# A change to a kernel

A Trainium2 kernel in Tile for eight cores. Each change is traced through the code before it is run; then its result is given, and at the end why.

## The inputs

From the reference program:

~~~python
D_MODEL = 1024
BATCH = 1
SEQ = 512
DEPTH = 2
D_MIX = D_MODEL
CA = D_MIX // 2
A_GROUPS = 8
CONV_WIDTH = 31
CB = D_MIX // 2
GB = 4
DB = CB // GB
CHUNK = 128
N_HEADS = 16
HEAD_DIM = D_MIX // N_HEADS
Q_BLOCK = 128
D_FF = 2816
N_EVEN = (DEPTH + 1) // 2
N_ODD = DEPTH // 2
EPS = 1e-6
kernel_name = "hybrid_conv_gmlp_stickbreaking_macaron"
_drawn_inputs = setup_float32
def setup_float32(seed: int = 0) -> dict:
    key = jax.random.key(0)
    ks = iter(jax.random.split(key, 32))
    f32 = jnp.float32
    def nrm(shape, fan_in):
        return jax.random.normal(next(ks), shape, f32) * (fan_in ** -0.5)
    def gain(shape):
        return 1.0 + 0.02 * jax.random.normal(next(ks), shape, f32)
    def bias(shape, s=0.02):
        return s * jax.random.normal(next(ks), shape, f32)
    return {
        "x": jax.random.normal(next(ks), (BATCH, SEQ, D_MODEL), f32),
        "g_ffn1": gain((DEPTH, D_MODEL)),
        "w_ffn1_gate": nrm((DEPTH, D_MODEL, D_FF), D_MODEL),
        "w_ffn1_up": nrm((DEPTH, D_MODEL, D_FF), D_MODEL),
        "w_ffn1_down": nrm((DEPTH, D_FF, D_MODEL), D_FF),
        "g_mix": gain((DEPTH, D_MODEL)),
        "w_in_ab": nrm((N_EVEN, D_MODEL, 2 * CA + 2 * CB), D_MODEL),
        "conv_w": nrm((N_EVEN, CONV_WIDTH, CA), CONV_WIDTH),
        "conv_b": bias((N_EVEN, CA)),
        "ln_a_g": gain((N_EVEN, CA)),
        "ln_a_b": bias((N_EVEN, CA)),
        "ln_v_g": gain((N_EVEN, GB, DB)),
        "ln_v_b": bias((N_EVEN, GB, DB)),
        "sp_w": nrm((N_EVEN, GB, CHUNK, CHUNK), CHUNK),
        "sp_b": 1.0 + bias((N_EVEN, GB, CHUNK), 0.1),
        "w_out_ab": nrm((N_EVEN, CA + CB, D_MODEL), CA + CB),
        "w_qkv": nrm((N_ODD, D_MODEL, 3 * D_MIX), D_MODEL),
        "w_o": nrm((N_ODD, D_MIX, D_MODEL), D_MIX),
        "g_ffn2": gain((DEPTH, D_MODEL)),
        "w_ffn2_gate": nrm((DEPTH, D_MODEL, D_FF), D_MODEL),
        "w_ffn2_up": nrm((DEPTH, D_MODEL, D_FF), D_MODEL),
        "w_ffn2_down": nrm((DEPTH, D_FF, D_MODEL), D_FF),
        "g_final": gain((D_MODEL,)),
    }
def setup_float32(seed=0):
    import zlib
    import numpy as np
    out = dict(_drawn_inputs(seed))
    spreads = {}
    factors = {'g_ffn1': 4.817,
     'g_mix': 2.753,
     'conv_b': 3.974,
     'ln_a_g': 7.214,
     'ln_a_b': 7.502,
     'ln_v_g': 7.275,
     'ln_v_b': 7.749,
     'g_ffn2': 6.987,
     'g_final': 2.824}
    for name, (base, spread) in spreads.items():
        noise = np.random.default_rng([zlib.crc32(name.encode()), seed]).standard_normal(out[name].shape)
        drawn = base * np.exp(spread * noise) if base else spread * noise
        out[name] = __import__('jax').numpy.asarray(drawn.astype(out[name].dtype))
    for name, factor in factors.items():
        out[name] = (out[name] * factor).astype(out[name].dtype)
    return out
def setup_inputs():
    return {k: jnp.asarray(v).astype(jnp.bfloat16) for k, v in setup_float32(0).items()}
~~~

## The kernel

This version passes the check below.

~~~python
from concourse import mybir
import concourse.bass as bass
from concourse.masks import make_identity
G = [list(range(8))]
BF = mybir.dt.bfloat16
F32 = mybir.dt.float32
ACT = mybir.ActivationFunctionType
ALU = mybir.AluOpType
AX = mybir.AxisListType
EPS = 1e-6
ALL8 = ("core_a", "core_b", "hbm")
def input_shard_spec():
    spec = {}
    for n in ("ffn1", "ffn2"):
        spec[f"w_{n}_gate"] = (None, None, ALL8)
        spec[f"w_{n}_up"] = (None, None, ALL8)
        spec[f"w_{n}_down"] = (None, ALL8, None)
    spec["conv_w"] = (None, None, ALL8)
    spec["conv_b"] = (None, ALL8)
    spec["ln_a_g"] = (None, ALL8)
    spec["ln_a_b"] = (None, ALL8)
    spec["ln_v_g"] = (None, ("core_a", "core_b"), "hbm")
    spec["ln_v_b"] = (None, ("core_a", "core_b"), "hbm")
    spec["sp_w"] = (None, ("core_a", "core_b"), None, None)
    spec["sp_b"] = (None, ("core_a", "core_b"), None)
    spec["w_o"] = (None, ALL8, None)
    return spec
def kernel(tc, ins, outs):
    nc = tc.nc
    out = outs[0]
    from contextlib import ExitStack
    ctx = ExitStack()
    with ctx:
        const = ctx.enter_context(tc.sbuf_pool(name="const", bufs=1))
        wp = ctx.enter_context(tc.sbuf_pool(name="wp", bufs=1))
        hp = ctx.enter_context(tc.sbuf_pool(name="hp", bufs=2))
        work = ctx.enter_context(tc.sbuf_pool(name="work", bufs=2))
        psm = ctx.enter_context(tc.psum_pool(name="psm", bufs=6))
        pst = ctx.enter_context(tc.psum_pool(name="pst", bufs=2))
        pid = nc.sync.partition_id()
        E_ = mybir.EngineType
        ctx.enter_context(tc.manual_schedule(engines={E_.PE, E_.Activation, E_.DVE, E_.Pool, E_.SP}))
        W = {}
        flat = {}
        queue = []
        def later(o, i):
            queue.append((o, i))
        def ffn_weights(n, l):
            t = wp.tile([128, 8704], BF, name=f"w_{n}_{l}")
            flat[n, l] = t
            g = t[:, 0:2816].rearrange("p (k f) -> p k f", k=8)
            u = t[:, 2816:5632].rearrange("p (k f) -> p k f", k=8)
            d = t[:, 5632:8704].rearrange("p (k f) -> p k f", k=3)
            W[n, l] = (g, u, d)
            gs = ins[f"w_{n}_gate"][l].rearrange("(k p) f -> p k f", p=128)
            us = ins[f"w_{n}_up"][l].rearrange("(k p) f -> p k f", p=128)
            ds_ = ins[f"w_{n}_down"][l]
            for q in range(2):
                later(g[:, 4 * q:4 * q + 4], gs[:, 4 * q:4 * q + 4])
                later(u[:, 4 * q:4 * q + 4], us[:, 4 * q:4 * q + 4])
            for q in range(3):
                w = min(128, 352 - 128 * q)
                later(d[0:w, q], ds_[128 * q:128 * q + w])
        def issue(n=1, after=None):
            for _ in range(min(n, len(queue))):
                o, i = queue.pop(0)
                dma = nc.sync.dma_start(out=o, in_=i)
                if after is not None:
                    tc.add_manual_dep(dma.ins, after.ins.name, mybir.DependencyInfo(mybir.DependencyClass.Sync, mybir.DependencyReason.DATA), reason="pace loads")
        warm = const.tile([128, 1], F32, name="warm")
        nc.vector.memset(warm[:], 0.0)
        nc.scalar.activation(warm[:], warm[:], ACT.Silu)
        vrowa = const.tile([16, 128], BF, name="vrowa")
        nc.scalar.dma_start(out=vrowa[:], in_=ins["g_ffn1"][:, :].rearrange("l (k p) -> (l k) p", p=128))
        xt = [const.tile([128, 1024], BF, name=f"xt{i}") for i in range(4)]
        def load_x(i):
            nc.sync.dma_start(out=xt[i][:], in_=ins["x"][0, i * 128:(i + 1) * 128, :])
        load_x(0)
        load_x(1)
        ffn_weights("ffn1", 0)
        issue(4)
        load_x(2)
        load_x(3)
        issue(3)
        xrow = const.tile([64, 1024], BF, name="xrow")
        for c in range(2):
            nc.sync.dma_start(out=xrow[32 * c:32 * c + 32], in_=ins["x"][0, bass.ds(pid * 32 + 256 * c, 32), :])
        vrow = const.tile([64, 128], BF, name="vrow")
        nc.vector.memset(vrow[:], 0.0)
        cbrow = const.tile([1, 64], BF, name="cbrow")
        spw = const.tile([128, 128], BF, name="spw")
        spb = const.tile([1, 128], BF, name="spb")
        lvg = const.tile([128, 64], BF, name="lvg")
        lvb = const.tile([128, 64], BF, name="lvb")
        def small_loads():
            nc.gpsimd.dma_start(out=vrow[0:16], in_=ins["g_mix"][:, :].rearrange("l (k p) -> (l k) p", p=128))
            nc.gpsimd.dma_start(out=vrow[16:32], in_=ins["g_ffn2"][:, :].rearrange("l (k p) -> (l k) p", p=128))
            nc.gpsimd.dma_start(out=vrow[32:40], in_=ins["g_final"][:].rearrange("(k p) -> k p", p=128))
            nc.gpsimd.dma_start(out=vrow[41:42, 0:64], in_=ins["ln_a_g"][:, :])
            nc.gpsimd.dma_start(out=vrow[42:43, 0:64], in_=ins["ln_a_b"][:, :])
            nc.gpsimd.dma_start(out=vrow[48:63, :], in_=ins["conv_w"][0, 0:30, :].rearrange("(k j) c -> k (j c)", j=2))
            nc.gpsimd.dma_start(out=vrow[63:64, 0:64], in_=ins["conv_w"][0, 30:31, :])
            nc.gpsimd.dma_start(out=cbrow[:], in_=ins["conv_b"][:, :])
            nc.gpsimd.dma_start(out=spw[:], in_=ins["sp_w"][0, 0])
            nc.gpsimd.dma_start(out=spb[:], in_=ins["sp_b"][0])
            nc.gpsimd.dma_start(out=lvg[:], in_=ins["ln_v_g"][0].to_broadcast([128, 64]))
            nc.gpsimd.dma_start(out=lvb[:], in_=ins["ln_v_b"][0].to_broadcast([128, 64]))
        win = wp.tile([128, 8, 320], BF, name="win")
        wi = ins["w_in_ab"][0].rearrange("(k p) f -> p k f", p=128)
        sib = nc.s_assert_within(pid + 1 - (pid % 2) * 2, 0, 7)
        for j, off in enumerate((pid * 64, pid * 64 + 512, pid * 64 + 1024, pid * 64 + 1536, sib * 64 + 1536)):
            later(win[:, :, 64 * j:64 * j + 64], wi[:, :, bass.ds(off, 64)])
        wout = wp.tile([128, 1024], BF, name="wout")
        for j in range(2):
            later(wout[64 * j:64 * j + 64], ins["w_out_ab"][0, bass.ds(pid * 64 + 512 * j, 64), :])
        ffn_weights("ffn2", 0)
        ffn_weights("ffn1", 1)
        wqkv = wp.tile([128, 8, 384], BF, name="wqkv")
        wq = ins["w_qkv"][0].rearrange("(k p) f -> p k f", p=128)
        for j in range(3):
            for q in range(2):
                later(wqkv[:, 4 * q:4 * q + 4, 128 * j:128 * j + 128], wq[:, 4 * q:4 * q + 4, bass.ds(pid * 128 + 1024 * j, 128)])
        wo = wp.tile([128, 1024], BF, name="wo")
        later(wo[:], ins["w_o"][0])
        ffn_weights("ffn2", 1)
        ones = const.tile([128, 128], BF, name="ones")
        nc.vector.memset(ones[:], 1.0)
        ident = const.tile([128, 128], BF, name="ident")
        make_identity(nc, ident[:])
        mhalf = const.tile([128, 2], F32, name="mhalf")
        nc.vector.memset(mhalf[:], -0.5)
        onesd = const.tile([128, 128], BF, name="onesd")
        nc.vector.memset(onesd[:], 1.0 / 1024.0)
        nones = const.tile([128, 128], BF, name="nones")
        nc.vector.memset(nones[:], -1.0)
        negm = const.tile([128, 128], BF, name="negm")
        nc.vector.memset(negm[:], 0.0)
        ntri = const.tile([128, 128], BF, name="ntri")
        identf = const.tile([32, 32], F32, name="identf")
        nc.vector.tensor_copy(out=identf[:], in_=ident[0:32, 0:32])
        apad = const.tile([128, 544], BF, name="apad")
        wps_ = psm.tile([128, 128], F32, name="mm", tag="mm")
        for i in range(22):
            nc.tensor.matmul(wps_[:], ones[:], ones[:], start=True, stop=True)
        veca = const.tile([128, 16], F32, name="veca")
        vps = pst.tile([128, 16], BF, name="st", tag="st")
        nc.tensor.transpose(vps[:], vrowa[:], ident[0:16, 0:16])
        nc.vector.tensor_copy(out=veca[:], in_=vps[:])
        for i in range(12):
            nc.tensor.matmul(wps_[:], ones[:], ones[:], start=True, stop=True)
        vec = const.tile([128, 64], F32, name="vec")
        gcol = {("ffn1", 0): veca[:, 0:8], ("ffn1", 1): veca[:, 8:16], ("mix", 0): vec[:, 0:8], ("mix", 1): vec[:, 8:16],
                ("ffn2", 0): vec[:, 16:24], ("ffn2", 1): vec[:, 24:32], "final": vec[:, 32:40]}
        lag, lab = vec[0:64, 41:42], vec[0:64, 42:43]
        dconv = const.tile([128, 16, 64], BF, name="dconv")
        wsT = const.tile([128, 128], BF, name="wsT")
        hT = [None, None]
        def first_norm(c):
            h = [hp.tile([128, 8, 4, 32], BF, name=f"h{c}{q}", tag=f"h{c}{q}") for q in range(2)]
            hT[c] = (h, None)
            dgs = []
            for j in range(2):
                x = xt[2 * c + j]
                rs = work.tile([128, 1], F32, name="rs0")
                if c == 0:
                    sq = work.tile([128, 1024], BF, name="sqx", bufs=1)
                    ss = work.tile([128, 1], F32, name="ss0")
                    nc.scalar.activation(sq[:], x[:], ACT.Square, accum_out=ss[:])
                    nc.vector.tensor_scalar(out=rs[:], in0=ss[:], scalar1=1.0 / 1024.0, scalar2=EPS, op0=ALU.mult, op1=ALU.add)
                else:
                    bst = work.tile([128, 2, 6], F32, name="bst0")
                    for i in range(2):
                        nc.vector.bn_stats(out=bst[:, i, :], in_=x[:, 512 * i:512 * i + 512])
                    mv = work.tile([128, 2], F32, name="bmv0")
                    nc.vector.bn_aggr(out=mv[:], in_=bst[:])
                    m2 = work.tile([128, 1], F32, name="m20")
                    nc.vector.scalar_tensor_tensor(out=m2[:], in0=mv[:, 0:1], scalar=mv[:, 0:1], in1=mv[:, 1:2], op0=ALU.mult, op1=ALU.add)
                    nc.vector.tensor_scalar_add(out=rs[:], in0=m2[:], scalar1=EPS)
                nc.gpsimd.tensor_tensor(out=rs[:], in0=rs[:], in1=mhalf[:, 0:1], op=ALU.pow)
                dgs.append(rs)
            yield
            g = gcol["ffn1", 0]
            for j in range(2):
                x = xt[2 * c + j]
                dg = work.tile([128, 128], BF, name="dg")
                nc.vector.tensor_scalar_mul(out=dg[:], in0=ident[:], scalar1=dgs[j][:])
                for q in range(2):
                    tp = psm.tile([128, 4, 128], F32, name="mm", tag="mm")
                    for k in range(4):
                        kk = 4 * q + k
                        nc.tensor.matmul(tp[:, k, :], x[:, kk * 128:(kk + 1) * 128], dg[:], start=(k == 0), stop=(k == 3), skip_group_check=True)
                    if q == 0:
                        nc.vector.tensor_tensor(out=h[q][:, 4 * j:4 * j + 4], in0=tp[:].rearrange("p k (r t) -> p r k t", t=32),
                                                in1=g[:, 0:4].unsqueeze(1).unsqueeze(3).to_broadcast([128, 4, 4, 32]), op=ALU.mult)
                    else:
                        for k in range(4):
                            nc.scalar.activation(h[q][:, 4 * j:4 * j + 4, k, :], tp[:, k, :].rearrange("p (r t) -> p r t", t=32), ACT.Copy, scale=g[:, 4 + k:5 + k])
                if j == 0:
                    yield
            yield
        xo = [const.tile([128, 8, 32], F32, name=f"xo{c}") for c in range(2)]
        def own_x():
            xps = psm.tile([128, 8, 64], BF, name="mm", tag="mm")
            for k in range(8):
                nc.tensor.transpose(xps[:, k, :], xrow[:, k * 128:(k + 1) * 128], ident[0:64, 0:64])
            for c in range(2):
                nc.vector.tensor_copy(out=xo[c][:], in_=xps[:, :, 32 * c:32 * c + 32])
        def more_constants():
            nc.gpsimd.memset(apad[:], 0.0)
            vps = pst.tile([128, 64], BF, name="st", tag="st")
            nc.tensor.transpose(vps[:], vrow[:], ident[0:64, 0:64])
            nc.vector.tensor_copy(out=vec[:], in_=vps[:])
            id2 = const.tile([128, 64], F32, name="id2")
            nc.vector.tensor_add(out=id2[:], in0=ident[:, 0:64], in1=ident[:, 64:128])
            nc.vector.tensor_scalar_mul(out=id2[:], in0=id2[:], scalar1=0.5)
            nc.gpsimd.tensor_tensor(out=dconv[:], in0=id2[:].unsqueeze(1).to_broadcast([128, 16, 64]),
                                    in1=vec[:, 48:64].unsqueeze(2).to_broadcast([128, 16, 64]), op=ALU.mult)
            wps = pst.tile([128, 128], BF, name="st", tag="st")
            nc.tensor.transpose(wps[:], spw[:], ident[:])
            nc.vector.tensor_copy(out=wsT[:], in_=wps[:])
            nc.gpsimd.affine_select(out=wsT[:], in_=wsT[:], compare_op=ALU.is_ge, fill=0.0, base=0,
                                    pattern=[[1, 128]], channel_multiplier=-1)
            nc.gpsimd.affine_select(out=ntri[:], in_=nones[:], compare_op=ALU.is_ge, fill=0.0, base=0,
                                    pattern=[[-1, 128]], channel_multiplier=1)
            nc.gpsimd.affine_select(out=negm[:], in_=negm[:], compare_op=ALU.is_gt, fill=-30000.0, base=0,
                                    pattern=[[1, 128]], channel_multiplier=-1)
        ownr = [None, None]
        def preload(func):
            nc.scalar.activation(warm[:], warm[:], func)
        def rhs_of(h, k):
            return h[k // 4][:, :, k % 4, :]
        def norm_steps(c, stage_recv, scale, gkey, own_r, on_pe, busy_act):
            x = xo[c]
            g = gcol[gkey]
            final = gkey == "final"
            sqs = []
            state = {}
            gather = ExitStack()
            def open_gather(outs, stream):
                state["cc"] = gather.enter_context(tc.collective(replica_groups=G, shared_outs=outs, sems=len(outs), stream=stream))
            def send(i, dst, src, every):
                cc = state["cc"]
                inc = cc.remote_dma_broadcast_einops(dst, src, remote_sem=cc.sems[i], repeat="R P F -> S P R F")
                cc.wait_inc(cc.sems[i], inc, acquire=[every])
            if final:
                xgs = []
            else:
                h = [hp.tile([128, 8, 4, 32], BF, name=f"h{c}{q}", tag=f"h{c}{q}") for q in range(2)]
                r = hp.tile([128, 8, 32], F32, name=f"r{c}", tag=f"r{c}")
            def piece(q):
                if q == 0 and not final:
                    open_gather([h[0][:], h[1][:], r[:]], f"ag{c}")
                xq = x[:, 4 * q:4 * q + 4, :]
                if on_pe:
                    ps = psm.tile([128, 128], F32, name="mm", tag="mm")
                    for R in range(8):
                        nc.tensor.matmul(ps[:], ident[:], stage_recv[q][:, R, :], start=(R == 0), stop=(R == 7))
                    red = ps[:].rearrange("p (m t) -> p m t", t=32)
                else:
                    rt = work.tile([128, 4, 32], F32, name=f"red{c}")
                    nc.vector.tensor_reduce(out=rt[:].rearrange("p m t -> p (m t)"), in_=stage_recv[q][:].rearrange("p r f -> p f r"), axis=AX.X, op=ALU.add)
                    red = rt[:]
                if own_r is None:
                    nc.vector.scalar_tensor_tensor(out=xq, in0=red, scalar=scale, in1=xq, op0=ALU.mult, op1=ALU.add)
                else:
                    rr = work.tile([128, 4, 32], F32, name=f"rr{c}")
                    nc.vector.scalar_tensor_tensor(out=rr[:], in0=red, scalar=scale, in1=own_r.unsqueeze(1).to_broadcast([128, 4, 32]), op0=ALU.mult, op1=ALU.mult)
                    nc.vector.tensor_tensor(out=xq, in0=rr[:], in1=xq, op=ALU.add)
                xg = work.tile([128, 4, 32], BF, name=f"xg{c}")
                nc.vector.tensor_tensor(out=xg[:], in0=xq, in1=g[:, 4 * q:4 * q + 4].unsqueeze(2).to_broadcast([128, 4, 32]), op=ALU.mult)
                sq = work.tile([128, 4, 32], BF, name=f"sq{c}")
                if on_pe and not final:
                    nc.vector.tensor_tensor(out=sq[:], in0=xq, in1=xq, op=ALU.mult)
                else:
                    nc.scalar.activation(sq[:], xq, ACT.Square)
                sqs.append(sq)
                if final:
                    xgs.append(xg)
                    return
                send(q, h[q][:].rearrange("p r m t -> p r (m t)"), xg[:].rearrange("p m t -> p (m t)"), h[q][:])
            def stats():
                sps = pst.tile([32, 1], F32, name="st", tag="st")
                for k in range(8):
                    nc.tensor.matmul(sps[:], sqs[k // 4][:, k % 4, :], onesd[:, 0:1], start=(k == 0), stop=(k == 7))
                ms = work.tile([32, 1], F32, name=f"ms{c}")
                nc.vector.tensor_scalar_add(out=ms[:], in0=sps[:], scalar1=EPS)
                nc.gpsimd.tensor_tensor(out=ms[:], in0=ms[:], in1=mhalf[0:32, 0:1], op=ALU.pow)
                state["ms"] = ms
                if final:
                    for q in range(2):
                        rows = psm.tile([32, 512], BF, name="mm", tag="mm")
                        for k in range(4):
                            nc.tensor.transpose(rows[:, k * 128:(k + 1) * 128], xgs[q][:, k, :], ident[:])
                        state[q] = rows
            def gather_rms():
                rps = pst.tile([128, 32], F32, name="st", tag="st")
                nc.tensor.matmul(rps[:], state["ms"][:].to_broadcast([32, 128]), identf[:], start=True, stop=True)
                rs = hp.tile([128, 32], F32, name=f"rsend{c}", tag=f"rsend{c}")
                if busy_act:
                    nc.vector.tensor_copy(out=rs[:], in_=rps[:])
                else:
                    nc.scalar.copy(out=rs[:], in_=rps[:])
                send(2, r[:], rs[:], r[:])
                gather.close()
                hT[c] = (h, r[:].rearrange("p r t -> p (r t)"))
                ownr[c] = rs[:]
            def gather_rows():
                every = flat[("ffn1", "ffn2")[c], 0][0:32, 0:8192].rearrange("p (q r f) -> p q r f", q=2, r=8)
                open_gather([every[:, 0], every[:, 1]], f"fin{c}")
                for q in range(2):
                    y = work.tile([32, 512], BF, name=f"y{q}")
                    if q == 0 and c == 1:
                        nc.scalar.activation(y[:], state[q][:], ACT.Copy, scale=state["ms"][:])
                    else:
                        nc.vector.tensor_scalar_mul(out=y[:], in0=state[q][:], scalar1=state["ms"][:])
                    send(q, every[:, q], y[:], every[:, q])
                gather.close()
                for q in range(2):
                    nc.sync.dma_start(out=out[0, 256 * c:256 * c + 256, 512 * q:512 * q + 512].rearrange("(r p) f -> p r f", p=32), in_=every[:, q])
            return [lambda: piece(0), lambda: piece(1), stats, gather_rows if final else gather_rms]
        def project_out(c, lhs, rhs, nk, recvs, done, dve=False):
            exchange = ExitStack()
            for q in range(2):
                recvs.append(hp.tile([128, 8, 128], BF, name=f"recv{c}{q}", tag=f"recv{c}{q}", bufs=1))
            for q in range(2):
                stage = hp.tile([128, 8, 4, 32], BF, name=f"stage{c}{q}", tag=f"stage{c}{q}", bufs=1)
                for m2 in range(2):
                    ps = psm.tile([128, 2, 256], F32, name="mm", tag="mm")
                    for k in range(nk):
                        for mm in range(2):
                            m = 4 * q + 2 * m2 + mm
                            last = nc.tensor.matmul(ps[:, mm, :], lhs(k, m), rhs(k), start=(k == 0 and mm == 0), stop=(k == nk - 1), skip_group_check=True)
                    o = stage[:, :, 2 * m2:2 * m2 + 2, :].rearrange("p s m t -> p m s t")
                    i = ps[:].rearrange("p m (s t) -> p m s t", t=32)
                    if dve == 2 or dve and m2 == 1:
                        nc.vector.tensor_copy(out=o, in_=i)
                    else:
                        nc.scalar.copy(out=o, in_=i)
                    if m2 == 0:
                        yield last
                if q == 0:
                    cc = exchange.enter_context(tc.collective(replica_groups=G, shared_outs=[t[:] for t in recvs], sems=2, stream=f"rs{c}"))
                recv = recvs[q]
                inc = cc.remote_dma_broadcast_einops(recv[:], stage[:].rearrange("p s m t -> p s (m t)"), remote_sem=cc.sems[q], rearrange="R P S F -> S P R F")
                cc.wait_inc(cc.sems[q], inc, acquire=[recv[:]])
                if q == 1:
                    exchange.close()
                    done.append(True)
                yield last
        def ffn(c, key, recvs, done):
            wg, wu, wd = W[key]
            acts = [None] * 3
            pss = {}
            sgs = {}
            def width(m):
                return 128 if m < 2 else 96
            for kind, m in (("g", 0), ("g", 1), ("u", 0), ("g", 2), ("u", 1), ("u", 2)):
                h, r = hT[c]
                mw = width(m)
                w = wg if kind == "g" else wu
                ps = psm.tile([128, 256], F32, name="mm", tag="mm")
                for k in range(8):
                    last = nc.tensor.matmul(ps[0:mw], w[:, k, m * 128:m * 128 + mw], rhs_of(h, k), start=(k == 0), stop=(k == 7))
                if kind == "g":
                    sg = work.tile([128, 256], F32, name=f"sg{c}{m}", bufs=1)
                    if r is None:
                        nc.scalar.activation(sg[0:mw], ps[0:mw], ACT.Silu)
                    else:
                        gn = work.tile([128, 256], F32, name="gn")
                        nc.vector.tensor_tensor(out=gn[0:mw], in0=ps[0:mw], in1=r[0:mw], op=ALU.mult)
                        nc.scalar.activation(sg[0:mw], gn[0:mw], ACT.Silu)
                        if key == ("ffn2", 1) and c == 1:
                            nc.gpsimd.tensor_tensor(out=sg[0:mw], in0=sg[0:mw], in1=r[0:mw], op=ALU.mult)
                    sgs[m] = sg
                else:
                    a = work.tile([128, 256], BF, name=f"act{c}{m}", bufs=1)
                    nc.vector.tensor_tensor(out=a[0:mw], in0=sgs[m][0:mw], in1=ps[0:mw], op=ALU.mult)
                    acts[m] = a
                yield last
            yield from project_out(c, lambda k, m: wd[0:width(k), k, m * 128:(m + 1) * 128], lambda k: acts[k][0:width(k)], 3, recvs, done)
        def token_major(ps, r, c):
            sb = work.tile([128, 256], BF, name=f"tmaj{c}")
            nc.vector.tensor_tensor(out=sb[:], in0=ps[:], in1=r, op=ALU.mult)
            tp = pst.tile([128, 2, 128], BF, name="st", tag="st")
            for j in range(2):
                nc.tensor.transpose(tp[:, j, :], sb[:, j * 128:(j + 1) * 128], ident[:])
            return tp
        def project_in(w, h):
            ps = psm.tile([128, 256], F32, name="mm", tag="mm")
            mw = w.shape[2]
            for k in range(8):
                last = nc.tensor.matmul(ps[0:mw], w[:, k, :], rhs_of(h, k), start=(k == 0), stop=(k == 7))
            return ps, last
        def conv_mixer(c, recvs, done):
            h, r = hT[c]
            c0 = 30 + 256 * c
            vg, last = project_in(win[:, :, 0:128], h)
            gn = work.tile([64, 256], F32, name="gnc")
            nc.vector.scalar_tensor_tensor(out=gn[:], in0=vg[64:128, :], scalar=0.5, in1=r[64:128], op0=ALU.mult, op1=ALU.mult)
            th = work.tile([64, 256], F32, name="th")
            nc.scalar.activation(th[:], gn[:], ACT.Tanh)
            val = work.tile([64, 256], F32, name="val")
            nc.vector.tensor_tensor(out=val[:], in0=vg[0:64, :], in1=r[0:64], op=ALU.mult)
            yield last
            vps, last = project_in(win[:, :, 192:320], h)
            yield last
            ups = psm.tile([128, 256], F32, name="mm", tag="mm")
            for k in range(8):
                last = nc.tensor.matmul(ups[64:128, :], win[:, k, 128:192], rhs_of(h, k), start=(k == 0), stop=(k == 7))
            nc.vector.scalar_tensor_tensor(out=apad[0:64, c0:c0 + 256], in0=th[:], scalar=1.0, in1=val[:], op0=ALU.add, op1=ALU.mult)
            nc.vector.scalar_tensor_tensor(out=apad[64:128, c0 - 1:c0 + 255], in0=th[:], scalar=1.0, in1=val[:], op0=ALU.add, op1=ALU.mult)
            yield last
            y = psm.tile([128, 2, 64], F32, name="mm", tag="mm")
            def conv(j):
                for kk in range(16):
                    t0 = 2 * kk + 256 * c + 128 * j
                    nc.tensor.matmul(y[:, j, :], apad[:, t0:t0 + 128], dconv[:, kk, :], start=(j == 0 and kk == 0), stop=False, skip_group_check=True)
                return nc.tensor.matmul(y[:, j, :], ones[0:1, :], cbrow[:], start=False, stop=True, skip_group_check=True)
            yield conv(0)
            stg = hp.tile([128, 8, 2, 6], F32, name=f"stg{c}", tag=f"stg{c}")
            gather = ExitStack()
            cc = gather.enter_context(tc.collective(replica_groups=G, shared_outs=[stg[:]], sems=1, stream=f"st{c}"))
            sb = work.tile([128, 256], BF, name="tmaj")
            nc.vector.tensor_tensor(out=sb[:], in0=vps[:], in1=r, op=ALU.mult)
            tp = pst.tile([128, 2, 128], BF, name="st", tag="st")
            for j in range(2):
                nc.tensor.transpose(tp[:, j, :], sb[:, j * 128:(j + 1) * 128], ident[:])
            st = work.tile([128, 2, 6], F32, name="bst")
            mv = work.tile([128, 2, 2], F32, name="bmv")
            for j in range(2):
                nc.vector.bn_stats(out=st[:, j], in_=tp[:, j, :])
            for j in range(2):
                nc.vector.bn_aggr(out=mv[:, j], in_=st[:, j])
            vr = work.tile([128, 2], F32, name="vr")
            nc.vector.tensor_scalar_add(out=vr[:], in0=mv[:, :, 1], scalar1=EPS)
            nc.gpsimd.tensor_tensor(out=vr[:], in0=vr[:], in1=mhalf[:], op=ALU.pow)
            yield last
            last = conv(1)
            sts = work.tile([128, 2, 6], F32, name="sts")
            for j in range(2):
                nc.vector.bn_stats(out=sts[:, j, :], in_=y[:, j, :])
            inc = cc.remote_dma_broadcast_einops(stg[:].rearrange("p r j s -> p r (j s)"), sts[:].rearrange("p j s -> p (j s)"), remote_sem=cc.sems[0], repeat="R P F -> S P R F")
            cc.wait_inc(cc.sems[0], inc, acquire=[stg[:]])
            gather.close()
            yield last
            mva = work.tile([128, 2, 2], F32, name="mva")
            for j in range(2):
                nc.vector.bn_aggr(out=mva[:, j], in_=stg[:, :, j, :])
            rn = work.tile([128, 2], F32, name="rn")
            nc.vector.tensor_scalar_add(out=rn[:], in0=mva[:, :, 1], scalar1=EPS)
            nc.gpsimd.tensor_tensor(out=rn[:], in0=rn[:], in1=mhalf[:], op=ALU.pow)
            yield last
            vb = work.tile([128, 2, 64], BF, name="vbf")
            for j in range(2):
                vn = work.tile([128, 64], F32, name=f"vn{j}")
                nc.vector.scalar_tensor_tensor(out=vn[:], in0=tp[:, j, 0:64], scalar=mv[:, j, 0:1], in1=lvg[:], op0=ALU.subtract, op1=ALU.mult)
                nc.vector.scalar_tensor_tensor(out=vb[:, j], in0=vn[:], scalar=vr[:, j:j + 1], in1=lvb[:], op0=ALU.mult, op1=ALU.add)
            us = work.tile([128, 256], F32, name="us")
            nc.vector.tensor_tensor(out=us[64:128], in0=ups[64:128], in1=r[64:128], op=ALU.mult)
            ab = work.tile([128, 256], BF, name=f"ab{c}", bufs=1)
            yield last
            spp = psm.tile([128, 256], F32, name="mm", tag="mm")
            for j in range(2):
                nc.tensor.matmul(spp[64:128, j * 128:(j + 1) * 128], vb[:, j], wsT[:], start=(j == 0), stop=False, skip_group_check=True)
                last = nc.tensor.matmul(spp[64:128, j * 128:(j + 1) * 128], ones[0:1, 0:64], spb[:], start=False, stop=True, skip_group_check=True)
            an = work.tile([128, 2, 64], BF, name="an")
            for j in range(2):
                nc.vector.tensor_scalar(out=an[:, j], in0=y[:, j, :], scalar1=mva[:, j, 0:1], scalar2=rn[:, j:j + 1], op0=ALU.subtract, op1=ALU.mult)
            nc.vector.tensor_tensor(out=ab[64:128], in0=us[64:128], in1=spp[64:128], op=ALU.mult)
            at = pst.tile([64, 2, 128], BF, name="st", tag="st")
            for j in range(2):
                last = nc.tensor.transpose(at[:, j, :], an[:, j], ident[:])
            nc.scalar.activation(ab[0:64], at[:].rearrange("p j t -> p (j t)"), ACT.Silu, bias=lab, scale=lag)
            yield last
            yield from project_out(c, lambda k, m: wout[:, m * 128:(m + 1) * 128], lambda k: ab[:], 1, recvs, done, dve=True)
        kT = const.tile([128, 512], BF, name="kT")
        vS = const.tile([128, 4, 128], BF, name="vS")
        def attention(c, recvs, done):
            h, r = hT[c]
            ps, last = project_in(wqkv[:, :, 128:256], h)
            nc.vector.tensor_tensor(out=kT[:, 256 * c:256 * c + 256], in0=ps[:], in1=r, op=ALU.mult)
            yield last
            qT = work.tile([128, 256], BF, name="qT")
            ps, last = project_in(wqkv[:, :, 0:128], h)
            nc.vector.scalar_tensor_tensor(out=qT[:], in0=ps[:], scalar=0.125, in1=r, op0=ALU.mult, op1=ALU.mult)
            yield last
            ps, last = project_in(wqkv[:, :, 256:384], h)
            sb = work.tile([128, 256], BF, name="tmaj")
            nc.vector.tensor_tensor(out=sb[:], in0=ps[:], in1=r, op=ALU.mult)
            yield last
            nb = 2 * c + 2
            lo = [128 if i == nb - 1 else 0 for i in range(nb)]
            sp = {}
            aa = {}
            def logits(hd, i2):
                p0 = 64 * hd
                t = psm.tile([128, 2, 256], F32, name="mm", tag="mm")
                for i in (2 * i2, 2 * i2 + 1):
                    zz = t[:, i % 2, :]
                    nc.tensor.matmul(zz[:, lo[i]:256], kT[p0:p0 + 64, i * 128:(i + 1) * 128], qT[p0:p0 + 64, lo[i]:256],
                                     start=(i % 2 == 0), stop=False, skip_group_check=True)
                    if i >= nb - 2:
                        d0 = 0 if i == nb - 2 else 128
                        nc.tensor.matmul(zz[:, d0:d0 + 128], ident[:], negm[:], start=False, stop=False, skip_group_check=True)
                return t
            for hd in range(2):
                for i2 in reversed(range(nb // 2)):
                    t = logits(hd, i2)
                    s = work.tile([128, 2, 256], BF, name=f"sp{c}{hd}{i2}", bufs=1)
                    for i in (2 * i2 + 1, 2 * i2):
                        if i == nb - 1 or i == nb - 2:
                            nc.scalar.activation(s[:, i % 2, lo[i]:256], t[:, i % 2, lo[i]:256], ACT.Softplus)
                        sp[i, hd] = s[:, i % 2, :]
                    if i2 != nb // 2 - 1:
                        nc.scalar.activation(s[:], t[:], ACT.Softplus)
                if hd == 0:
                    tp = pst.tile([128, 2, 128], BF, name="st", tag="st")
                    for j in range(2):
                        nc.tensor.transpose(tp[:, j, :], sb[:, j * 128:(j + 1) * 128], ident[:])
                    nc.vector.tensor_copy(out=vS[:, 2 * c:2 * c + 2, :], in_=tp[:])
                else:
                    if c == 1:
                        preload(ACT.Exp)
                yield last
            for hd in range(2):
                for i2 in reversed(range(nb // 2)):
                    t = logits(hd, i2)
                    a = work.tile([128, 2, 256], BF, name=f"at{hd}{i2}", bufs=1)
                    for i in (2 * i2 + 1, 2 * i2):
                        for j in range(i, nb):
                            last = nc.tensor.matmul(t[:, i % 2, lo[j]:256], (ntri if j == i else nones)[:], sp[j, hd][:, lo[j]:256],
                                                    start=False, stop=(j == nb - 1), skip_group_check=True)
                    for i in (2 * i2 + 1, 2 * i2):
                        if i == nb - 1 or i == nb - 2:
                            nc.scalar.activation(a[:, i % 2, lo[i]:256], t[:, i % 2, lo[i]:256], ACT.Exp)
                        aa[i, hd] = a[:, i % 2, :]
                    if i2 != nb // 2 - 1:
                        nc.scalar.activation(a[:], t[:], ACT.Exp)
                if hd == 1 and c == 1:
                    preload(ACT.Silu)
                yield last
            ops_ = psm.tile([128, 256], F32, name="mm", tag="mm")
            for hd in range(2):
                p0 = 64 * hd
                for i in range(nb):
                    last = nc.tensor.matmul(ops_[p0:p0 + 64, lo[i]:256], vS[:, i, p0:p0 + 64], aa[i, hd][:, lo[i]:256], start=(i == 0), stop=(i == nb - 1), skip_group_check=True)
            oT = work.tile([128, 256], BF, name="oT")
            nc.vector.tensor_copy(out=oT[:], in_=ops_[:])
            yield last
            yield from project_out(c, lambda k, m: wo[:, m * 128:(m + 1) * 128], lambda k: oT[:], 1, recvs, done, dve=True)
        stages = [
            (lambda c, rv, dn: ffn(c, ("ffn1", 0), rv, dn), 0.5, ("mix", 0)),
            (conv_mixer, 1.0, ("ffn2", 0)),
            (lambda c, rv, dn: ffn(c, ("ffn2", 0), rv, dn), 0.5, ("ffn1", 1)),
            (lambda c, rv, dn: ffn(c, ("ffn1", 1), rv, dn), 0.5, ("mix", 1)),
            (attention, 1.0, ("ffn2", 1)),
            (lambda c, rv, dn: ffn(c, ("ffn2", 1), rv, dn), 0.5, "final"),
        ]
        steps = [None, None]
        norms = [[], []]
        lastmm = [None]
        def half(c):
            for st, (fn, scale, gkey) in enumerate(stages):
                recvs = []
                done = []
                own = None
                it = fn(c, recvs, done)
                for last in it:
                    if own is None and st in (0, 2, 3, 5) and (st, c) != (5, 1):
                        own = ownr[c]
                    if done:
                        norms[c].extend(norm_steps(c, recvs, scale, gkey, own, (st, c) in ((0, 1), (1, 0), (3, 1), (4, 0), (5, 1)), (st, c) in ((3, 1), (4, 0))))
                    lastmm[0] = last
                    yield
        steps = [half(0), half(1)]
        def run(script):
            for ch in script:
                if ch in "AB":
                    next(steps["AB".index(ch)])
                elif ch in "ab":
                    norms["ab".index(ch)].pop(0)()
                elif ch == "L":
                    issue(1, lastmm[0])
        prep = first_norm(0)
        for _ in prep:
            pass
        issue(11)
        small_loads()
        prep = first_norm(1)
        run("A")
        next(prep)
        run("AAAAA")
        next(prep)
        next(prep)
        run("AA")
        own_x()
        run("A")
        more_constants()
        run("A")
        run("aBLBaBLBBaLBBaBBB")
        ffn_a = "bALAbALAALbAAbAAA"
        ffn_b = ffn_a.replace("A", "B").replace("b", "a")
        run("AbALbAbAbAABAABABAAAABBBaaBaBaBABBBB")
        run("bALbALAALbAAbAAA")
        run("aLBLBaBLBBLaBBaBBB")
        run("bLALAbALAALbAAbAAA")
        run("aLBLBaBLBBLaBBaBBB")
        preload(ACT.Softplus)
        run("AbAbAbAbALBBBBBLAABBAAAAABaBaaaBBB")
        run(ffn_a)
        run("L" * len(queue))
        run("aBBaBBBBaBBBBa")
        run("bbbb")
~~~

## The check

Each version is built for the chip and then run in the instruction-level simulator with its race detector on. The run must end, and the outputs must be finite and agree with the reference within bounds. A version can fail by a data race, a semaphore race, a deadlock, NaN or inf, wrong values, a read of memory that it has not written, or a refusal by the build. The simulator fills memory that was never written with NaN and refuses most reads of bytes that still belong to an earlier tile. Tile gives a tile its slot at its first write; tiles of one tag take their slots in the order in which the code first writes them, while other ready work may be reordered; a deadlock over slots is found when the kernel is built. The race detector takes semaphore waits and drains, with what follows from them, as order. Queue order serves between TensorE's matmuls and transposes, except in the row-tile case below; on another engine it does not order a compute instruction's write after an earlier compute instruction's read, whatever the distance. It also counts as data races, when nothing orders them, two engines on one PSUM bank and 32-partition quadrant, reads included; two matmuls from different row tiles of one tiling mode into one bank and quadrant; and two Pool instructions in which different Q7 cores both read or both write the same 16 partitions, the cores being counted from each operand's start partition. A wait on an engine's compute instruction covers its earlier compute instructions. Most reads of SBUF or PSUM bytes last written under another tensor's name are refused, padding included.

## Change 1, to the kernel above

~~~diff
--- before.py
+++ after.py
@@ -409,6 +409,8 @@
                 last = nc.tensor.matmul(ups[64:128, :], win[:, k, 128:192], rhs_of(h, k), start=(k == 0), stop=(k == 7))
             nc.vector.scalar_tensor_tensor(out=apad[0:64, c0:c0 + 256], in0=th[:], scalar=1.0, in1=val[:], op0=ALU.add, op1=ALU.mult)
             nc.vector.scalar_tensor_tensor(out=apad[64:128, c0 - 1:c0 + 255], in0=th[:], scalar=1.0, in1=val[:], op0=ALU.add, op1=ALU.mult)
+            sb = work.tile([128, 256], BF, name="tmaj")
+            nc.vector.tensor_tensor(out=sb[:], in0=vps[:], in1=r, op=ALU.mult)
             yield last
             y = psm.tile([128, 2, 64], F32, name="mm", tag="mm")
             def conv(j):
@@ -420,8 +422,6 @@
             stg = hp.tile([128, 8, 2, 6], F32, name=f"stg{c}", tag=f"stg{c}")
             gather = ExitStack()
             cc = gather.enter_context(tc.collective(replica_groups=G, shared_outs=[stg[:]], sems=1, stream=f"st{c}"))
-            sb = work.tile([128, 256], BF, name="tmaj")
-            nc.vector.tensor_tensor(out=sb[:], in0=vps[:], in1=r, op=ALU.mult)
             tp = pst.tile([128, 2, 128], BF, name="st", tag="st")
             for j in range(2):
                 nc.tensor.transpose(tp[:, j, :], sb[:, j * 128:(j + 1) * 128], ident[:])
@@ -525,7 +525,7 @@
             for hd in range(2):
                 for i2 in reversed(range(nb // 2)):
                     t = logits(hd, i2)
-                    a = work.tile([128, 2, 256], BF, name=f"at{hd}{i2}", bufs=1)
+                    a = work.tile([128, 2, 256], BF, name=f"at{c}{hd}{i2}", bufs=1)
                     for i in (2 * i2 + 1, 2 * i2):
                         for j in range(i, nb):
                             last = nc.tensor.matmul(t[:, i % 2, lo[j]:256], (ntri if j == i else nones)[:], sp[j, hd][:, lo[j]:256],
@@ -547,7 +547,7 @@
             oT = work.tile([128, 256], BF, name="oT")
             nc.vector.tensor_copy(out=oT[:], in_=ops_[:])
             yield last
-            yield from project_out(c, lambda k, m: wo[:, m * 128:(m + 1) * 128], lambda k: oT[:], 1, recvs, done, dve=True)
+            yield from project_out(c, lambda k, m: wo[:, m * 128:(m + 1) * 128], lambda k: oT[:], 1, recvs, done, dve=2 - c)
         stages = [
             (lambda c, rv, dn: ffn(c, ("ffn1", 0), rv, dn), 0.5, ("mix", 0)),
             (conv_mixer, 1.0, ("ffn2", 0)),
@@ -569,16 +569,22 @@
                     if own is None and st in (0, 2, 3, 5) and (st, c) != (5, 1):
                         own = ownr[c]
                     if done:
-                        norms[c].extend(norm_steps(c, recvs, scale, gkey, own, (st, c) in ((0, 1), (1, 0), (3, 1), (4, 0), (5, 1)), (st, c) in ((3, 1), (4, 0))))
+                        norms[c].extend(norm_steps(c, recvs, scale, gkey, own, (st, c) in ((0, 1), (1, 0), (1, 1), (3, 1), (4, 0), (4, 1), (5, 1)), (st, c) in ((3, 1), (4, 0))))
                     lastmm[0] = last
                     yield
         steps = [half(0), half(1)]
+        def fill(n):
+            ps = psm.tile([128, 128], F32, name="mm", tag="mm")
+            for _ in range(n):
+                nc.tensor.matmul(ps[:], ones[:], ones[:], start=True, stop=True)
         def run(script):
             for ch in script:
                 if ch in "AB":
                     next(steps["AB".index(ch)])
                 elif ch in "ab":
                     norms["ab".index(ch)].pop(0)()
+                elif ch == "F":
+                    fill(20)
                 elif ch == "L":
                     issue(1, lastmm[0])
         prep = first_norm(0)
@@ -597,17 +603,15 @@
         run("A")
         more_constants()
         run("A")
-        run("aBLBaBLBBaLBBaBBB")
-        ffn_a = "bALAbALAALbAAbAAA"
-        ffn_b = ffn_a.replace("A", "B").replace("b", "a")
-        run("AbALbAbAbAABAABABAAAABBBaaBaBaBABBBB")
-        run("bALbALAALbAAbAAA")
-        run("aLBLBaBLBBLaBBaBBB")
-        run("bLALAbALAALbAAbAAA")
-        run("aLBLBaBLBBLaBBaBBB")
+        run("aBLBaBLBBLBaBaBBB")
+        run("AbALbAbAbAABAABFABAAAABBBaaBaBaBABBBB")
+        run("ALAbALbALAbAbAAA")
+        run("aLBLBaBLBBLBaBaBBB")
+        run("bLALAbALAALAbAbAAA")
+        run("aLBLBaBLBBLBaBaBBB")
         preload(ACT.Softplus)
         run("AbAbAbAbALBBBBBLAABBAAAAABaBaaaBBB")
-        run(ffn_a)
+        run("ALAbAbALAAbAbAAA")
         run("L" * len(queue))
         run("aBBaBBBBaBBBBa")
         run("bbbb")
~~~

### Trace

1. The diff, hunk by hunk.
 - Conv mixer: the `sb` tile (tag `tmaj`, 512 bytes, two slots) and its DVE multiply from `vps` move from the fifth part of the generator to the third.
 - Attention: the `at{hd}{i2}` tags gain `{c}`, so four tags of 1024 bytes become six.
 - Attention's `project_out` gets `dve=2 - c`: 2 for half 0, 1 for half 1.
 - `norm_steps`: `on_pe` also holds for (1,1) and (4,1). Those pieces take an `mm` PSUM tile, and their squares go to DVE.
 - `fill(n)` and the script letter `F`: one `mm` tile, 20 matmuls, no reader.
 - Scripts: the first through sixth runs and the last A run are rewritten. They move `a`/`b` steps and may change the number of `L` letters, each of which issues one queued weight DMA.

2. The moved `sb`. `vps` is written at generator step 2 by `project_in(win[:, :, 192:320], h)`, and `r` comes from `hT[c]` at the start. At step 3 both have writers. The readers of `sb` are the transposes in step 5, still after it in the code. A's step 3 is A3 and A's transposes come at A5. B3 comes after A9. Two slots hold both. The DVE multiply reads PSUM in one operand only (`vps`), with `r` in SBUF, which is legal. `vps` now frees sooner. Nothing is lost here.

3. The `at` tags. Half 0 has `nb = 2`, so it uses `at000`, `at010`; half 1 uses `at100`, `at101`, `at110`, `at111`. Growth is 2 KiB. Roughly: wp 84992 bytes (four weight tiles of 17408, plus 5120, 2048, 6144, 2048), hp about 39 KiB, const about 20 KiB, work about 48 KiB. That gives about 190 KiB of the 208 KiB that the Trainium skill's SBUF page gives as usable, so there is space. Unwritten columns: block `i = nb-1` writes only `lo[i]:256`, and the read uses `aa[i, hd][:, lo[i]:256]`, the same range.

4. `dve=2 - c`. For c=0, `dve == 2` is true for both m2, so DVE evacuates all four PSUM tiles. For c=1, `dve and m2 == 1` gives the earlier split. Each half writes disjoint columns of `stage`, all of which precede the broadcast. Closed by `if dve == 2 or dve and m2 == 1`.

5. `on_pe` for (1,1) and (4,1). The `recv` tiles are bf16 [128, 8, 128], and eight identity matmuls accumulate them into [128, 128] fp32, 512 bytes of one bank, with `start=(R == 0)`. `red` is read from PSUM by one DVE instruction, whose other tensor input `xq` is in SBUF. `own_r` is None for stages 1 and 4, so the first branch runs. `sq` is bf16 from fp32 `xq`. All of these are legal.

6. `F` and the slots. In "AbALbAbAbAABAABFABAAAA…" the `F` follows A8 and B2. Live `mm` tiles there are A's `y` (until the `an` instructions of A9) and B's `vps`; A's `ups` was consumed in A8, B's `vg` in B1. The fill tile makes three of six. The next ones, A's `spp` and B's `ups`, fit. The 20 matmuls read `ones`, written long before, and each has `start=True`. No cycle over slots appears.

7. Step counts. `ffn` yields 6+4 = 10, `conv_mixer` 9+4 = 13, attention 8+4 = 12. New strings: first has 10 B and 4 a. Second has 14 A (13 and one of the next stage), 13 B, 4 a, 4 b. Third has 9 A, 4 b, completing 10 A. Fourth has 10 B, 4 a; fifth 10 A, 4 b; sixth 10 B, 4 a. The last A run "ALAbAbALAAbAbAAA" has 10 A, 4 b. Each group of four norm steps is popped before the first step of that half's next stage, so no empty pop and no stale `hT`.

8. Does every weight DMA still precede its reader? Queue contents: `ffn1,0` has 4+3 = 7, drained by `issue(4)` and `issue(3)`. Then `win` 5, `wout` 2, `ffn2,0` 7, `ffn1,1` 7, `wqkv` 6, `wo` 1, `ffn2,1` 7, in all 35. `issue(11)` takes `win`, `wout` and the four gate/up pieces of `ffn2,0`; 24 remain: 3 + 7 + 6 + 1 + 7.

9. `L` letters in the new scripts: first 3, second 1, third "ALAbALbALAbAbAAA" 3, fourth 4, fifth 4, sixth 4, attention run 2. The sum is 21. After the first run the three `ffn2,0` downs are issued. After the third run four of `ffn1,1` are issued (its gate and up). The fourth run issues its three downs and one `wqkv` piece. The fifth brings `wqkv` to 5, and the sixth issues the last `wqkv`, `wo` and two of `ffn2,1`. The attention run brings `ffn2,1` to four, its gate and up. All these precede their readers. The three downs of `ffn2,1` remain.

10. The last A run. The removed `ffn_a`, "bALAbALAALbAAbAAA", has three `L`, after A1, A3 and A5, so 21 + 3 = 24 and the queue emptied before A7. The new "ALAbAbALAAbAbAAA" reads A, L, A, b, A, b, A, L, A, A, b, A, b, A, A, A: two `L`, after A1 and A4. They issue `d[0:128, 0]` and `d[0:128, 1]`. The third, `later(d[0:w, q], …)` with q = 2, w = 96, stays queued until `run("L" * len(queue))`, which comes after the whole A run.

11. The reader: A7 enters `project_out` with `nk = 3`, lhs `wd[0:width(k), k, m * 128:(m + 1) * 128]`. At m = 0, k = 2 it loads `wd[0:96, 2, 0:128]`, bytes of `w_ffn2_1` columns 7680 to 8703. Has anything else written them? The tile has its own name in a one-slot pool, and `later` for this piece is the only writer; `gather_rows` reuses only `flat[..., 0]`. So A7 to A10 read the piece before its DMA is traced. Tile then makes that DMA wait for the readers, not the reverse. All m from 0 to 7 are affected, on every schedule. Half 1 reads after the DMA and is fine.

12. Weighing. The other hunks close at the lines quoted. The one certain fault is the missing third `L`: the matmuls of the last FFN, half 0, take a third of their down weight from SBUF that has never been written. In the simulator such bytes are NaN, so NaN would follow into half 0's output, but the read of unwritten memory is met first. The forecast is a failure by that read, with NaN as the next candidate label.

Verdict before the run: it reads memory that it has not written, or goes out of bounds (chance of passing: 3 in 100).

### Result

The version read memory that it had not written, or went out of bounds.

~~~text
concourse.bass_interp.WorkerFailure: Worker process crashed during simulation: 1 (exit code 1), 2 (exit code 1), 3 (exit code 1), 4 (exit code 1), 5 (exit code 1), 6 (exit code 1), 7 (exit code 1), 8 (exit code 1)
Worker 1 raised RuntimeError: Attempt to read data for sbuf tensor w_ffn2_1_176 (id: 26) accessed memory that's uninitialized
(The other workers' errors are in this exception's `raised`, and on stderr.)
~~~

## Trying a fix

Steps 10 and 11 found it: `w_ffn2_1` in the message is the tile whose third down piece stays queued when A7 of the last A run reads `wd[0:96, 2, …]`. A repair must issue that piece before A7; one `L` after A5 keeps the rewritten norm order.

~~~diff
--- before.py
+++ after.py
@@ -612,5 +612,5 @@
         preload(ACT.Softplus)
         run("AbAbAbAbALBBBBBLAABBAAAAABaBaaaBBB")
-        run("ALAbAbALAAbAbAAA")
+        run("ALAbAbALALAbAbAAA")
         run("L" * len(queue))
         run("aBBaBBBBaBBBBa")
~~~

The scripts' `L` letters now sum to 3+1+3+4+4+4+2+3 = 24, the length of the queue, so the last down piece is traced after A5 and the matmuls of A7 wait for it. The patch adds no tile and no `a` or `b` step. Its pacing edge points back to A5's matmul, so it closes no cycle. The build already passed with the new tiles; what remains is a race or wrong values hidden behind the refused read. Chance of passing: 91 in 100.

The patched version passed the check.

The run confirms that one `L` before A7 is enough and that the whole script set passes; the patched version was not run on a chip. It cures the fault: the third down piece is again traced before its readers. It gives up no hunk and only paces that DMA behind A5's matmul. An `L` after A6 would also precede A7. No run tested the other hunks alone.

## Why change 1 failed

The deciding rule is the order in which the code is traced: a read traced before its DMA cannot wait for it. Before the change, the scripts held 3+1+3+4+4+4+2+3 = 24 `L`, with the last one after A5, so `run("L" * len(queue))` found the queue empty. A chip (not run) would multiply whatever bytes lay there, so its values could not be relied on.

The trace in hindsight. The forecast of the failure was right. Steps 9 to 11 decided it, and their script totals and queue order hold on a recount. In step 11, columns 7680 to 8703 are those of the whole third down piece; the slice `wd[0:96, 2, 0:128]` that m = 0 reads is columns 7680 to 7807.

Step 12 is false in "a third of their down weight": the missing piece is 96 of 352 rows, about 27 percent.

The result settles that the simulator refuses the read before any NaN is reported. The other hunks are untouched by the repair, and the patched version passes the check with them.

To carry over. When a hand-written schedule string that also paces loads is rewritten, recount its load letters against the queue, and check that each queued piece, the last included, is issued before the step that first reads it.
